# A change to a kernel

A Trainium2 kernel in Tile. Each change is traced through the code before it is run; then its result is given, and at the end why.

## The inputs

From the reference program:

~~~python
D_MODEL = 1024
BATCH = 1
SEQ = 512
DEPTH = 2
GRID_W = 64
CTX_LEN = 256
HEAD_DIM = 64
MIX_WIDTH = D_MODEL
N_GROUPS = 4
GROUP_WIDTH = MIX_WIDTH // N_GROUPS
DIFF_HEADS = GROUP_WIDTH // HEAD_DIM
DIFF_QK_DIM = HEAD_DIM // 2
SWA_HEADS = GROUP_WIDTH // HEAD_DIM
SWA_KV_HEADS = 2
SWA_GROUP = SWA_HEADS // SWA_KV_HEADS
SWA_WINDOW = 128
SWA_BLOCK = 128
NA_HEADS = GROUP_WIDTH // HEAD_DIM
NA_ROWS_MAX = 8
NA_COLS = 16
SCONV_CH = GROUP_WIDTH
SCONV_WIDTH = 3
D_FF = 2816
FFN_CONV_WIDTH = 3
Q_BLOCK = 128
ROPE_THETA = 10000.0
EPS = 1e-6
NEG_INF = -1e30
A_Q = DIFF_HEADS * 2 * DIFF_QK_DIM
A_K = A_Q
A_V = DIFF_HEADS * HEAD_DIM
A_COLS = A_Q + A_K + A_V
B_Q = SWA_HEADS * HEAD_DIM
B_KV = SWA_KV_HEADS * HEAD_DIM
B_COLS = B_Q + 2 * B_KV
C_W = NA_HEADS * HEAD_DIM
C_COLS = 3 * C_W
D_COLS = 3 * SCONV_CH
IN_COLS = A_COLS + B_COLS + C_COLS + D_COLS
kernel_name = "hybrid_parallel_heads_diffusion_trunk"
_drawn_inputs = setup_inputs
def setup_inputs(seed: int = 0) -> dict:
    key = jax.random.key(seed)
    ks = jax.random.split(key, 24)
    f32 = jnp.float32
    nrm = lambda k, shape, s: jax.random.normal(k, shape, f32) * s
    return {
        "x": nrm(ks[0], (BATCH, SEQ, D_MODEL), 1.0),
        "c": nrm(ks[1], (BATCH, D_MODEL), 1.0),
        "ctx": nrm(ks[2], (BATCH, CTX_LEN, D_MODEL), 1.0),
        "c_ctx": nrm(ks[3], (D_MODEL,), 1.0),
        "norm_mix_w": 1.0 + nrm(ks[4], (DEPTH, D_MODEL), 0.01),
        "norm_ffn_w": 1.0 + nrm(ks[5], (DEPTH, D_MODEL), 0.01),
        "w_mod": nrm(ks[6], (DEPTH, D_MODEL, 6 * D_MODEL), 0.5 * D_MODEL ** -0.5),
        "b_mod": nrm(ks[7], (DEPTH, 6 * D_MODEL), 0.02),
        "w_in": nrm(ks[8], (DEPTH, D_MODEL, IN_COLS), D_MODEL ** -0.5),
        "w_out": nrm(ks[9], (DEPTH, MIX_WIDTH, D_MODEL), MIX_WIDTH ** -0.5),
        "diff_lambda_q1": nrm(ks[10], (DEPTH, DIFF_QK_DIM), 0.1),
        "diff_lambda_k1": nrm(ks[11], (DEPTH, DIFF_QK_DIM), 0.1),
        "diff_lambda_q2": nrm(ks[12], (DEPTH, DIFF_QK_DIM), 0.1),
        "diff_lambda_k2": nrm(ks[13], (DEPTH, DIFF_QK_DIM), 0.1),
        "diff_subln_w": 1.0 + nrm(ks[14], (DEPTH, HEAD_DIM), 0.01),
        "swa_sink": nrm(ks[15], (DEPTH, SWA_HEADS), 0.5),
        "na_rpb": nrm(ks[16], (DEPTH, NA_HEADS, 2 * NA_ROWS_MAX - 1, 2 * NA_COLS - 1), 0.02),
        "sconv_w": nrm(ks[17], (DEPTH, SCONV_WIDTH, SCONV_CH), SCONV_WIDTH ** -0.5),
        "ffn_w_up": nrm(ks[18], (DEPTH, D_MODEL, 2 * D_FF), D_MODEL ** -0.5),
        "ffn_conv_w": nrm(ks[19], (DEPTH, FFN_CONV_WIDTH, 2 * D_FF), FFN_CONV_WIDTH ** -0.5),
        "ffn_conv_b": nrm(ks[20], (DEPTH, 2 * D_FF), 0.02),
        "ffn_w_down": nrm(ks[21], (DEPTH, D_FF, D_MODEL), D_FF ** -0.5),
        "final_norm_w": 1.0 + nrm(ks[22], (D_MODEL,), 0.01),
    }
def setup_inputs(seed=0):
    import zlib
    import numpy as np
    out = dict(_drawn_inputs(seed))
    spreads = {}
    factors = {'norm_mix_w': 8.0,
     'norm_ffn_w': 64.0,
     'diff_lambda_q1': 27.044,
     'diff_lambda_k1': 32.45,
     'diff_lambda_q2': 51.648,
     'diff_lambda_k2': 40.168,
     'diff_subln_w': 64.0,
     'swa_sink': 8.0,
     'na_rpb': 64.0,
     'ffn_conv_b': 56.346,
     'final_norm_w': 31.727}
    for name, (base, spread) in spreads.items():
        noise = np.random.default_rng([zlib.crc32(name.encode()), seed]).standard_normal(out[name].shape)
        drawn = base * np.exp(spread * noise) if base else spread * noise
        out[name] = __import__('jax').numpy.asarray(drawn.astype(out[name].dtype))
    for name, factor in factors.items():
        out[name] = (out[name] * factor).astype(out[name].dtype)
    return out
~~~

## The kernel

This version passes the check below. Parts that the changes do not touch are left out, as marked.

~~~python
import math
from contextlib import ExitStack
import numpy as np
import concourse.bass as bass
import concourse.tile as tile
from concourse import mybir
F32 = mybir.dt.float32
F32R = mybir.dt.float32r
AF = mybir.ActivationFunctionType
ALU = mybir.AluOpType
AX = mybir.AxisListType
D = 1024
KT = 8
SEQ = 512
CTX = 256
T = SEQ + CTX
DEPTH = 2
DFF = 2816
NF = DFF // 128
EPS = 1e-6
NEG = -(2.0 ** 100)
BIG = 2.0 ** 64 * (1 - 2.0 ** -23)
FMAX64 = 2.0 ** 122 * (1 - 2.0 ** -18)
CHUNKS = [(0, 8), (8, 15), (15, 22)]
W0 = [0, 8, 24, 32]
CTYPE = [0, 1, 1, 2]
COFF = [16, 8, 0]
O_BMOD, O_NM, O_NF, O_CONV, O_SCONV, O_LAM, O_SUB, O_SINK = 0, 48, 56, 64, 240, 246, 374, 375
NPAR = 379
SEGS = [(0, SEQ), (SEQ, T)]
HALVES = [(0, SEQ // 2), (SEQ // 2, SEQ)]
def f32v(ap):
    return ap.bitcast(F32)
class Trunk:
    def __init__(self, tc, d, ctx):
        self.tc, self.nc, self.d, self.ctx = tc, tc.nc, d, ctx
        self.n = 0
    def pool(self, name, bufs, **kw):
        return self.tc.tile_pool(name=name, bufs=bufs, **kw)
    def build(self):
        nc, tc, d = self.nc, self.tc, self.d
        ctx = self.ctx
# ... lines 43 to 48 stand in the diff
        self.silc = c.tile([128, KT, 32], F32, name="silc")
        self.par = [c.tile([128, NPAR], F32, name=f"par{l}") for l in range(DEPTH)]
        self.fin = c.tile([128, KT], F32, name="fin")
        self.mod = [c.tile([128, 48, 2], F32, name=f"mod{l}") for l in range(DEPTH)]
        self.amix = [c.tile([128, KT, 2], F32, name=f"amix{l}") for l in range(DEPTH)]
        self.affn = [c.tile([128, KT, 2], F32, name=f"affn{l}") for l in range(DEPTH)]
        self.ident = c.tile([128, 128], F32, name="ident")
        self.identr = c.tile([128, 128], F32R, name="identr")
        self.ones = c.tile([128, 128], F32, name="ones")
        self.ones64 = c.tile([128, 128], F32, name="ones64")
        self.maskb = c.tile([128, 384], F32R, name="maskb")
        self.maskc = c.tile([128, 3, 32], F32, name="maskc")
        self.epst = c.tile([128, 1], F32, name="epst")
        self.epst2 = c.tile([128, 1], F32, name="epst2")
        cc = self.sm.tile([128, KT, 2], F32, name="cc")
        nc.sync.dma_start(out=cc, in_=d["cc"])
        nc.vector.memset(self.silc, 0.0)
        nc.scalar.activation(out=self.silc[:, :, 0:2], in_=cc, func=AF.Silu)
        nc.vector.memset(self.ones, 1.0 / D)
# ... lines 68 to 74 stand in the diff
        x = []
        for k in range(KT):
            x.append(self.xp.tile([128, T], F32, tag="x", name="x"))
            nc.sync.dma_start(out=x[k], in_=d["xT"][:, k])
        for l in range(DEPTH):
            nc.sync.dma_start(out=self.par[l], in_=d["par"][l])
        nc.scalar.copy(out=self.identr, in_=self.ident)
        for h in (0, 1, 4, 5, 2, 3, 6, 7):
            self.mod_half(0, h)
        nc.sync.dma_start(out=self.ones64, in_=d["ones64"])
        nc.sync.dma_start(out=self.maskc, in_=d["maskc"])
        nc.sync.dma_start(out=self.fin, in_=d["fin"])
        mb = self.wp.tile([128, 384], F32, tag="raw", bufs=3, name="mb")
        nc.sync.dma_start(out=mb, in_=d["maskb"])
        nc.scalar.copy(out=self.maskb, in_=mb)
# ... lines 90 to 93 left out
        for l in range(DEPTH):
            need = l < DEPTH - 1
            NT = T if need else SEQ
            fes.close()
            with ExitStack() as es:
                self.mixing_pools(es)
                todo = []
                if l == 0:
                    todo = [lambda h=h: self.mod_half(0, h) for h in range(8, 20)]
# ... lines 103 to 105 left out
            segs = SEGS if need else HALVES
# ... lines 107 to 117 left out
            todo = []
            if need:
                todo = [lambda j=j: self.mod_dve(0, j, 2) for j in range(40, 48)]
# ... lines 121 to 125 left out
            def after(sg, l=l, need=need, x=x, y2=y2):
                if need:
# ... lines 128 to 131 left out
                    if sg[1] <= SEQ:
                        for k in range(KT):
                            nc.sync.dma_start(out=xd[:, k, sg[0]:sg[1]], in_=x[k][:, sg[0]:sg[1]])
                else:
                    self.final(x, sg)
            self.ffn(l, x, y, segs, todo, after)
            y = y2
        fes.close()
    def new_y(self):
# ... lines 141 to 157 stand in the diff
        nc = self.nc
        acc = self.ps.tile([128, 512], F32, tag="pj", bufs=2, name="macc")
        for kh in range(2):
            raw = self.wp.tile([128, 4, 256], F32, tag="raw", bufs=3, name="mraw")
            nc.sync.dma_start(out=raw, in_=self.d["wmod"][h, kh])
            for g in range(4):
                nc.tensor.matmul(acc[32 * g:32 * g + 32, 0:256], lhsT=self.silc[:, kh * 4 + g, :], rhs=raw[:, g, :],
                                 start=(kh == 0), stop=(kh == 1), tile_position=(0, 32 * g))
        ev = self.sm.tile([128, 256], F32, tag="mev", bufs=1, name="mev")
        nc.scalar.copy(out=ev, in_=acc[:, 0:256])
# ... lines 168 to 175 left out
    def mod_dve(self, l, j, kinds):
        nc = self.nc
        raw = self.cp.tile([128, D], F32, tag="mrow", bufs=2, name="mrow")
# ... lines 179 to 192 left out
    def rstd_of(self, x, a, b):
# ... lines 194 to 196 left out
        for k in range(KT):
            sq = self.u.tile([128, T], F32, tag="u", name="sq")
# ... lines 199 to 203 left out
        ms = self.ps.tile([128, 1024], F32, tag="sc", bufs=2, name="ms")
# ... lines 205 to 207 left out
        nc.vector.reciprocal(out=r[:, :n], in_=r[:, :n])
        return r
    def norm(self, x, y, sg, A, sh):
        nc = self.nc
        a, b = sg
        n = b - a
        j = 0 if b <= SEQ else 1
        r = self.rstd_of(x, a, b)
        for k in range(KT):
            t = self.u.tile([128, T], F32, tag="u", name="yt")
            yh, yl = y[k]
            nc.vector.scalar_tensor_tensor(out=t[:, :n], in0=x[k][:, a:b], scalar=A[:, k, j:j + 1],
                                           in1=r[:, :n], op0=ALU.mult, op1=ALU.mult)
            nc.scalar.activation(out=yh[:, a:b], in_=t[:, :n], func=AF.Identity, bias=sh[:, k, j:j + 1])
            nc.vector.scalar_tensor_tensor(out=yl[:, a:b], in0=t[:, :n], scalar=sh[:, k, j:j + 1],
                                           in1=f32v(yh[:, a:b]), op0=ALU.add, op1=ALU.subtract)
# ... lines 224 to 233 left out
    def weights(self, src, kk, fast=False):
        nc = self.nc
        raw = self.wp.tile([128, kk, 128], F32, tag="raw", bufs=3, name="raw")
        nc.sync.dma_start(out=raw, in_=src)
        wh = self.wp.tile([128, kk, 128], F32R, tag="wh", bufs=2, name="wh")
        wl = self.wp.tile([128, kk, 128], F32R, tag="wl", bufs=2, name="wl")
        nc.scalar.copy(out=wh, in_=raw)
# ... lines 241 to 244 left out
        wh, wl = w
# ... lines 246 to 251 left out
    def project(self, l, u, y, segs):
        w = self.weights(self.d["win"][l, u], KT)
        out = []
        for a, b in segs:
            p = self.ps.tile([128, 512], F32, tag="pj", bufs=2, name="pj")
            self.product(p[:, :b - a], w, y, a, b)
            out.append((p, a, b))
        if self.todo:
            self.todo.pop(0)()
        return out
    def evac(self, pr, scale=1.0):
        t = self.hl.tile([128, T], F32, tag="hl", name="ev")
        for p, a, b in pr:
            self.nc.scalar.activation(out=t[:, a:b], in_=p[:, :b - a], func=AF.Copy, scale=scale)
        return t
    def rotate(self, t, kind):
        nc = self.nc
        step = 8 if kind == 0 else 16
        mask = [i ^ step for i in range(32)]
        s = self.hl.tile([128, T], F32, tag="hl", name="rot")
        tab = self.wp.tile([128, 2, SEQ], F32, tag="raw", bufs=3, name="rope")
        nc.sync.dma_start(out=tab, in_=self.d["rope"][kind])
        nc.vector.stream_shuffle(out=s[:, :SEQ], in_=t[:, :SEQ], mask=mask)
        nc.gpsimd.tensor_tensor(out=t[:, :SEQ], in0=t[:, :SEQ], in1=tab[:, 0], op=ALU.mult)
        nc.vector.tensor_tensor(out=s[:, :SEQ], in0=s[:, :SEQ], in1=tab[:, 1], op=ALU.mult)
# ... lines 277 to 300 stand in the diff
            for i in range(n):
                nc.tensor.transpose(tp[:, i * 128:i * 128 + 128], blocks[i0 + i], self.ident)
            if dup:
                src = tp[:, :n * 128].rearrange("p (t j e) -> p t j e", j=2, e=64)
                for dd in range(2):
                    nc.scalar.copy(out=vh[:, i0:i0 + n, :, dd, :], in_=src)
                for dd in range(2):
                    nc.vector.tensor_tensor(out=vl[:, i0:i0 + n, :, dd, :], in0=src,
                                            in1=f32v(vh[:, i0:i0 + n, :, dd, :]), op=ALU.subtract)
            else:
# ... lines 311 to 317 stand in the diff
        nc = self.nc
        nm = self.small("nm")
        nc.vector.tensor_reduce(out=nm, in_=reg, axis=AX.X, op=ALU.max, negate=True)
        if sink is not None:
            nm2 = self.small("nm2")
            nc.vector.scalar_tensor_tensor(out=nm2, in0=sink, scalar=-1.0, in1=nm, op0=ALU.mult, op1=ALU.min)
            nm = nm2
        p = self.pp.tile([128, T], F32, tag="p", name="p")
        s = self.small("sum")
        nc.scalar.activation(out=p[:, :nk], in_=reg, func=AF.Exp, bias=nm, accum_out=s)
        if sink is not None:
            e = self.small("esink")
            nc.scalar.activation(out=e, in_=sink, func=AF.Exp, bias=nm)
            s2 = self.small("sum2")
            nc.vector.tensor_tensor(out=s2, in0=s, in1=e, op=ALU.add)
            s = s2
        r = self.small("rec")
        nc.vector.reciprocal(out=r, in_=s)
        return p, r
    def values(self, ps, vs):
# ... lines 338 to 340 left out
        for k0 in range(0, nkt, 2):
            n = min(2, nkt - k0)
            tp = self.ps.tile([128, 512], F32, tag="tp", bufs=1, name="wtp")
# ... lines 344 to 351 left out
            for i in range(n):
                k = k0 + i
                vh, vl = vs[k]
                sl = slice(i * 256, i * 256 + 256)
                nc.tensor.matmul(o[:, :256], lhsT=vh, rhs=wh[:, sl], start=(k == 0), stop=False)
                nc.tensor.matmul(o[:, :256], lhsT=vh, rhs=wl[:, sl], start=False, stop=False)
                nc.tensor.matmul(o[:, :256], lhsT=vl, rhs=wh[:, sl], start=False, stop=(k == nkt - 1))
        return o
    def scores(self, reg, q, ks, last=True):
        for i, k in enumerate(ks):
            self.nc.tensor.matmul(reg, lhsT=q, rhs=k, start=(i == 0), stop=(last and i == len(ks) - 1))
    def put(self, o, ot, q0, q1):
        nc = self.nc
# ... lines 365 to 387 stand in the diff
        init = 0.8 - 0.6 * math.exp(-0.3 * l)
        e = []
        for i in range(2):
            pr = self.sm.tile([128, 32], F32, tag="lp", bufs=2, name="lp")
            a = par[:, O_LAM + 64 * i:O_LAM + 64 * i + 32]
            b = par[:, O_LAM + 64 * i + 32:O_LAM + 64 * i + 64]
            nc.vector.tensor_tensor(out=pr, in0=a, in1=b, op=ALU.mult)
            s = self.small("ls")
            nc.vector.tensor_reduce(out=s, in_=pr, axis=AX.X, op=ALU.add)
            ex = self.small("lx")
            nc.scalar.activation(out=ex, in_=s, func=AF.Exp)
            e.append(ex)
        self.nlam = self.sm.tile([128, 1], F32, tag="nlam", bufs=1, name="nlam")
        nc.vector.tensor_tensor(out=self.nlam, in0=e[1], in1=e[0], op=ALU.subtract)
# ... lines 402 to 605 stand in the diff
                                            scalar=gate[:, m, (0 if b <= SEQ else 1):(1 if b <= SEQ else 2)],
                                            in1=x[m][:, a:b], op0=ALU.mult, op1=ALU.add)
    def w_out(self, l, s, x, sg):
        a, b = sg
        for m in range(KT):
            w = self.weights(self.d["wout"][l, m], KT, b - a == 256)
            p = self.ps.tile([128, 512], F32, tag="pj", bufs=2, name="po")
            self.product(p[:, :b - a], w, s, a, b)
            self.residual(p, x, self.mod[l][:, 16:24], m, a, b)
    def up(self, l, i, gv, y, psegs, segs, NT):
        nc = self.nc
        w = self.weights(self.d["wup"][l, i, gv], KT)
        p = self.ps.tile([128, 1024], F32, tag="sc", bufs=2, name="pu")
        for a, b in psegs:
            self.product(p[:, a:b], w, y, a, b)
        c0 = O_CONV + 4 * (i + NF * gv)
# ... lines 622 to 630 left out
    def ffn(self, l, x, y, segs, todo, after):
        nc = self.nc
        NT = segs[-1][1]
        cseg = SEGS if NT == T else SEGS[:1]
        gate = self.mod[l][:, 40:48]
        for k0, k1 in CHUNKS:
            G = []
            for i in range(k0, k1):
                pseg = segs if i == 0 else cseg
                ug = self.up(l, i, 0, y, pseg, cseg, NT)
                nc.scalar.activation(out=ug[:, :NT], in_=ug[:, :NT], func=AF.Silu)
                uv = self.up(l, i, 1, y, pseg, cseg, NT)
                nc.gpsimd.tensor_tensor(out=uv[:, :NT], in0=ug[:, :NT], in1=uv[:, :NT], op=ALU.mult)
                gt = self.g.tile([128, 2, T], F32R, tag="g", name="g")
# ... lines 645 to 651 stand in the diff
            for sweep in sweeps:
                for m in range(KT):
                    w = self.weights(self.d["wdn"][l, m, :, k0:k1], k1 - k0, sweep[0][1] - sweep[0][0] == 256)
                    for a, b in sweep:
# ... lines 656 to 665 stand in the diff
    rows, cols = (t // 64).astype(f), (t % 64).astype(f)
    rope = np.zeros((2, 128, 2, SEQ), f)
    for kind, dim in ((0, 32), (1, 64)):
        quarter = dim // 4
        freqs = (f(10000.0) ** (-(np.arange(quarter, dtype=f) / f(quarter)))).astype(f)
        for p in range(128):
# ... lines 672 to 677 left out
    maskb = np.zeros((128, 384), f)
# ... lines 679 to 681 left out
    maskc = np.zeros((128, 3, 32), f)
    c = np.arange(128) % 16
    for ty, i in ((0, 0), (1, 1), (2, 3)):
        cq = 16 * i + c[:, None]
        ck = W0[i] + np.arange(32)[None, :]
        st = np.clip(cq - 8, 0, 48)
        maskc[:, ty] = np.where((ck >= st) & (ck < st + 16), 0.0, NEG)
    ones64 = np.zeros((128, 128), f)
# ... lines 690 to 692 left out
def _layout(i):
    A = {k: np.asarray(v) for k, v in i.items()}
    L = DEPTH
# ... lines 696 to 706 left out
    par = np.zeros((L, 128, NPAR), np.float32)
# ... lines 708 to 741 left out
~~~

## The check

Each version is built for the chip and then run in the instruction-level simulator with its race detector on. The run must end, and the outputs must be finite and agree with the reference within bounds. A version can fail by a data race, a semaphore race, a deadlock, NaN or inf, wrong values, a read of memory that it has not written, or a refusal by the build. The simulator fills memory that was never written with NaN and refuses most reads of bytes that still belong to an earlier tile. Tile gives a tile its slot at its first write; tiles of one tag take their slots in the order in which the code first writes them, while other ready work may be reordered; a deadlock over slots is found when the kernel is built.

## Change 1, to the kernel above

~~~diff
--- before.py
+++ after.py
@@ -43,6 +43,7 @@
         self.const = ctx.enter_context(self.pool("const", 1))
         self.wp = ctx.enter_context(self.pool("wp", 1))
         self.s3 = ctx.enter_context(self.pool("s3", 16))
+        self.os = ctx.enter_context(self.pool("os", 3))
         self.sm = ctx.enter_context(self.pool("sm", 1))
         self.ps = ctx.enter_context(self.pool("ps", 1, space=bass.MemoryType.PSUM))
         c = self.const
@@ -68,7 +69,7 @@
         nc.vector.memset(self.epst, EPS)
         nc.vector.memset(self.epst2, EPS / 64)
         xd = tc.dram_tile([128, KT, T], F32, name="xspill")
-        self.od = tc.dram_tile([128, KT, T], F32, name="ospill")
+        self.od = tc.dram_tile([128, KT, 2, T], F32, name="ospill")
         fes = ExitStack()
         self.ffn_pools(fes)
         nc.sync.dma_start(out=self.ident, in_=d["ident"])
@@ -141,17 +142,17 @@
         return [tuple(self.s3.tile([128, T], F32R, tag="s3", name=n) for n in ("yh", "yl")) for _ in range(KT)]
     def mixing_pools(self, es):
         mk = lambda n, b: es.enter_context(self.pool(n, b, reuse_waits="tile"))
-        self.hl = mk("hl", 8)
-        self.stk = mk("stk", 10)
+        self.hl = mk("hl", 4)
+        self.hl2 = mk("hl2", 2)
+        self.stk = mk("stk", 5)
         self.vp = mk("vp", 4)
         self.wt = mk("wt", 2)
         self.cb = mk("cb", 2)
-        self.os = mk("os", 3)
         self.pp = mk("pp", 5)
     def ffn_pools(self, es):
         mk = lambda n, b: es.enter_context(self.pool(n, b, reuse_waits="tile"))
         self.xp = mk("xp", 8)
-        self.g = mk("g", 9)
+        self.g = mk("g", 8)
         self.cp = mk("cp", 1)
         self.u = mk("u", 6)
     def mod_half(self, l, h):
@@ -277,24 +278,27 @@
         nc.vector.tensor_tensor(out=t[:, :SEQ], in0=t[:, :SEQ], in1=s[:, :SEQ], op=ALU.add)
     def split(self, t, NT):
         nc = self.nc
-        h = self.hl.tile([128, T], F32R, tag="hl", name="hh")
-        lo = self.hl.tile([128, T], F32R, tag="hl", name="ll")
-        nc.scalar.copy(out=h[:, :NT], in_=t[:, :NT])
-        nc.vector.tensor_tensor(out=lo[:, :NT], in0=t[:, :NT], in1=f32v(h[:, :NT]), op=ALU.subtract)
-        return h, lo
+        hl = self.hl2.tile([128, 2, T], F32R, tag="hl2", name="hl2")
+        nc.scalar.copy(out=hl[:, 0, :NT], in_=t[:, :NT])
+        nc.vector.tensor_tensor(out=hl[:, 1, :NT], in0=t[:, :NT], in1=f32v(hl[:, 0, :NT]), op=ALU.subtract)
+        return hl
+    def stash(self, t, NT):
+        hl = self.split(t, NT)
+        self.n += 1
+        scr = self.tc.dram_tile([2, 128, T], F32, name=f"qk{self.n}")
+        self.nc.sync.dma_start(out=scr[:, :, :NT].rearrange("s p t -> p s t"), in_=f32v(hl[:, :, :NT]))
+        return scr
     def stack(self, pieces, NT):
-        s = self.stk.tile([128, T], F32R, tag="stk", name="stk")
+        s = self.stk.tile([128, 2, T], F32R, tag="stk", name="stk")
         o = 0
-        for src, p0, n in pieces:
-            self.nc.sync.dma_start(out=f32v(s[o:o + n, :NT]), in_=f32v(src[p0:p0 + n, :NT]))
+        for src in pieces:
+            n = src.shape[0]
+            self.nc.sync.dma_start(out=f32v(s[o:o + n, :, :NT]), in_=src)
             o += n
         return s
-    def v_tiles(self, t, blocks, dup=False):
+    def v_tiles(self, t, blocks, vh, vl, dup=False):
         nc = self.nc
         nb = len(blocks)
-        shape = [128, nb, 2, 2, 64] if dup else [128, nb, 128]
-        vh = self.vp.tile(shape, F32R, tag="v", name="vh")
-        vl = self.vp.tile(shape, F32R, tag="v", name="vl")
         for i0 in range(0, nb, 4):
             n = min(4, nb - i0)
             tp = self.ps.tile([128, 512], F32, tag="tp", bufs=1, name="vtp")
@@ -311,7 +315,6 @@
                 src = tp[:, :n * 128].rearrange("p (t e) -> p t e", e=128)
                 nc.scalar.copy(out=vh[:, i0:i0 + n], in_=src)
                 nc.vector.tensor_tensor(out=vl[:, i0:i0 + n], in0=src, in1=f32v(vh[:, i0:i0 + n]), op=ALU.subtract)
-        return vh, vl
     def small(self, name, w=1):
         return self.sm.tile([128, w], F32, tag="small", bufs=48, name=name)
     def soft(self, reg, nk, sink=None):
@@ -365,23 +368,46 @@
         nc.scalar.copy(out=ot[0:64, q0:q1], in_=o[0:64, 0:128])
         nc.vector.tensor_copy(out=ot[64:128, q0:q1], in_=o[64:128, 128:256])
     def mixing(self, l, y, need, todo):
-        nc = self.nc
-        lat, full = SEGS[:1], SEGS
-        qs = full if need else lat
+        qs = SEGS if need else SEGS[:1]
         NQ = T if need else SEQ
+        self.l, self.y, self.qs, self.NQ, self.todo = l, y, qs, NQ, todo
         self.neg_lambda(l)
-        self.todo = todo
-        for P in range(2):
-            self.keep(P, self.group_a(l, P, y, qs, NQ), NQ)
-        self.group_b(l, y, qs, NQ)
-        for P in range(2):
-            self.keep(4 + P, self.group_c(l, P, y, qs, NQ), NQ)
-        for j in range(2):
-            self.keep(6 + j, self.group_d(l, j, y, qs, NQ), NQ)
+        self.kept = {}
+        def mix(attn, prep, n_attn, n_prep):
+            done = 0
+            for i, _ in enumerate(attn):
+                while done * n_attn < (i + 1) * n_prep and next(prep, 0) != 0:
+                    done += 1
+            for _ in prep:
+                pass
+        def chain(*gens):
+            for g in gens:
+                yield from g
+        nt = NQ // 128
+        A = [GroupA(self, P) for P in range(2)]
+        B = GroupB(self)
+        C = [GroupC(self, P) for P in range(2)]
+        Dg = [GroupD(self, j) for j in range(2)]
+        for _ in A[0].prep():
+            pass
+        A[0].load()
+        mix(A[0].attend(), A[1].prep(), nt, 3)
+        A[1].load()
+        mix(A[1].attend(), B.prep(), nt, 4)
+        B.load()
+        mix(B.attend(), chain(C[0].prep(), C[1].prep()), 2 * nt, 6)
+        C[0].load()
+        mix(C[0].attend(), Dg[0].prep(), nt, 3)
+        C[1].load()
+        mix(C[1].attend(), Dg[1].prep(), nt, 3)
         while self.todo:
             self.todo.pop(0)()
-    def keep(self, k, ot, NQ):
-        self.nc.sync.dma_start(out=self.od[:, k, :NQ], in_=ot[:, :NQ])
+    def keep(self, k, ot):
+        if k >= 5:
+            self.kept[k] = ot
+            return
+        hl = self.split(ot, self.NQ)
+        self.nc.sync.dma_start(out=self.od[:, k, :, :self.NQ], in_=f32v(hl[:, :, :self.NQ]))
     def neg_lambda(self, l):
         nc = self.nc
         par = self.par[l]
@@ -402,204 +428,18 @@
         nc.vector.tensor_scalar(out=self.nlam, in0=self.nlam, scalar1=init, scalar2=None, op0=ALU.subtract)
         self.sublw = self.sm.tile([128, 1], F32, tag="sublw", bufs=1, name="sublw")
         nc.vector.tensor_scalar(out=self.sublw, in0=par[:, O_SUB:O_SUB + 1], scalar1=(1.0 - init) / 8, scalar2=None, op0=ALU.mult)
-    def group_a(self, l, P, y, qs, NQ):
-        nc = self.nc
-        st = []
-        for u, scale, segs in ((P, 32 ** -0.5, qs), (2 + P, 1.0, SEGS)):
-            t = self.evac(self.project(l, u, y, segs), scale)
-            self.rotate(t, 0)
-            NT = segs[-1][1]
-            h, lo = self.split(t, NT)
-            order = (h, h, lo, lo) if u < 2 else (h, lo, h, lo)
-            st.append([self.stack([(s, 32 * g, 32) for s in order], NT) for g in range(4)])
-        qst, kst = st
-        t = self.evac(self.project(l, 4 + P, y, SEGS))
-        vh, vl = self.v_tiles(t, [t[:, i * 128:i * 128 + 128] for i in range(6)])
-        ot = self.os.tile([128, T], F32, tag="o", name="oa")
-        for i in range(NQ // 128):
-            lo, hi = (0, T) if i < 4 else (SEQ, T)
-            nk = hi - lo
-            ws = []
-            for hh in range(2):
-                pr = []
-                for m in range(2):
-                    g = 2 * hh + m
-                    sc = self.ps.tile([128, 1024], F32, tag="sc", bufs=2, name="sca")
-                    q = qst[g][:, i * 128:i * 128 + 128]
-                    for a, b in SEGS:
-                        if a >= lo:
-                            self.scores(sc[:, a:b], q, [kst[g][:, a:b]])
-                    pr.append(self.soft(sc[:, lo:hi], nk))
-                (p1, r1), (p2, r2) = pr
-                c2 = self.small("c2")
-                nc.vector.tensor_tensor(out=c2, in0=r2, in1=self.nlam, op=ALU.mult)
-                nc.gpsimd.tensor_scalar(out=p1[:, :nk], in0=p1[:, :nk], scalar1=r1, scalar2=None, op0=ALU.mult)
-                nc.vector.scalar_tensor_tensor(out=p1[:, :nk], in0=p2[:, :nk], scalar=c2, in1=p1[:, :nk],
-                                               op0=ALU.mult, op1=ALU.add)
-                ws.append(p1)
-            kt0 = lo // 128
-            ov = self.values(ws, [(vh[:, k, :], vl[:, k, :]) for k in range(kt0, 6)])
-            self.put(ov, ot, i * 128, i * 128 + 128)
-        sq = self.hl.tile([128, T], F32, tag="hl", name="asq")
-        nc.vector.tensor_scalar(out=sq[:, :NQ], in0=ot[:, :NQ], scalar1=BIG, scalar2=-BIG, op0=ALU.min, op1=ALU.max)
-        nc.scalar.activation(out=sq[:, :NQ], in_=sq[:, :NQ], func=AF.Square)
-        ms = self.ps.tile([128, 1024], F32, tag="sc", bufs=2, name="ams")
-        for a, b in SEGS:
-            if a < NQ:
-                nc.tensor.matmul(ms[:, a:b], lhsT=self.ones64, rhs=sq[:, a:b], start=True, stop=True)
-        nc.vector.tensor_scalar(out=sq[:, :NQ], in0=ms[:, :NQ], scalar1=2.0 ** 122, scalar2=None, op0=ALU.min)
-        r = self.hl.tile([128, T], F32, tag="hl", name="arstd")
-        nc.scalar.activation(out=r[:, :NQ], in_=sq[:, :NQ], func=AF.Sqrt, scale=1.0 / 64, bias=self.epst2)
-        nc.vector.reciprocal(out=r[:, :NQ], in_=r[:, :NQ])
-        nc.vector.scalar_tensor_tensor(out=r[:, :NQ], in0=sq[:, :NQ], scalar=FMAX64, in1=r[:, :NQ],
-                                       op0=ALU.is_lt, op1=ALU.mult)
-        nc.vector.scalar_tensor_tensor(out=ot[:, :NQ], in0=ot[:, :NQ], scalar=self.sublw, in1=r[:, :NQ],
-                                       op0=ALU.mult, op1=ALU.mult)
-        return ot
-    def qk64(self, l, u, y, segs, scale, kind):
-        t = self.evac(self.project(l, u, y, segs), scale)
-        if kind is not None:
-            self.rotate(t, kind)
-        return self.split(t, segs[-1][1])
-    def group_b(self, l, y, qs, NQ):
-        nc = self.nc
-        h, lo = self.qk64(l, 8, y, SEGS, 1.0, 1)
-        kst = [[self.stack([(s, 64 * j, 64), (s, 64 * j, 64)], T) for s in (h, lo)] for j in range(2)]
-        t = self.evac(self.project(l, 9, y, SEGS))
-        vh, vl = self.v_tiles(t, [t[:, i * 128:i * 128 + 128] for i in range(6)], dup=True)
-        vs = lambda j, k: (vh[:, k, j].rearrange("p d e -> p (d e)"), vl[:, k, j].rearrange("p d e -> p (d e)"))
-        for j in range(2):
-            h, lo = self.qk64(l, 6 + j, y, qs, 0.125, 1)
-            qst = [self.stack([(h, 64 * g, 64), (lo, 64 * g, 64)], NQ) for g in range(2)]
-            ot = self.os.tile([128, T], F32, tag="o", name="ob")
-            for i in range(NQ // 128):
-                if i < 4:
-                    b0, b1 = max(i - 1, 0), min(i + 1, 3)
-                    nl = (b1 - b0 + 1) * 128
-                    kts = [4, 5] + list(range(b0, b1 + 1))
-                else:
-                    nl, kts = 0, [4, 5]
-                nk = CTX + nl
-                ws = []
-                for g in range(2):
-                    sc = self.ps.tile([128, 1024], F32, tag="sc", bufs=2, name="scb")
-                    q = qst[g][:, i * 128:i * 128 + 128]
-                    self.scores(sc[:, 256:512], q, [kst[j][0][:, SEQ:T], kst[j][1][:, SEQ:T]])
-                    if nl:
-                        reg = sc[:, 512:512 + nl]
-                        sl = slice(b0 * 128, b0 * 128 + nl)
-                        self.scores(reg, q, [kst[j][0][:, sl], kst[j][1][:, sl]], last=False)
-                        m0 = 128 * (b0 - (i - 1))
-                        nc.tensor.matmul(reg, lhsT=self.identr, rhs=self.maskb[:, m0:m0 + nl], start=False, stop=True)
-                    hd = 2 * j + g
-                    p, r = self.soft(sc[:, 256:256 + nk], nk, self.par[l][:, O_SINK + hd:O_SINK + hd + 1])
-                    nc.vector.tensor_scalar(out=p[:, :nk], in0=p[:, :nk], scalar1=r, scalar2=None, op0=ALU.mult)
-                    ws.append(p)
-                ov = self.values(ws, [vs(j, k) for k in kts])
-                self.put(ov, ot, i * 128, i * 128 + 128)
-            self.keep(2 + j, ot, NQ)
-    def bias_c(self, raw, ty):
-        nc = self.nc
-        f = self.cb.tile([128, 8, 32], F32, tag="bf", bufs=1, name="bf")
-        for r in range(8):
-            nc.gpsimd.tensor_tensor(out=f[:, r], in0=raw[:, r, COFF[ty]:COFF[ty] + 32],
-                                    in1=self.maskc[:, ty], op=ALU.add)
-        bh = self.cb.tile([128, 8, 32], F32R, tag="bh", bufs=3, name="bh")
-        bl = self.cb.tile([128, 8, 32], F32R, tag="bl", bufs=3, name="bl")
-        nc.scalar.copy(out=bh, in_=f)
-        nc.gpsimd.tensor_tensor(out=bl, in0=f, in1=f32v(bh), op=ALU.subtract)
-        return bh, bl
-    def group_c(self, l, P, y, qs, NQ):
-        nc = self.nc
-        t = self.hl.tile([128, T], F32, tag="hl", name="qc")
-        for p, a, b in self.project(l, 10 + P, y, qs):
-            if a == 0:
-                nc.scalar.activation(out=t[:, :SEQ].rearrange("p (i r c) -> p r i c", i=4, r=8),
-                                     in_=p.rearrange("p (r i c) -> p r i c", r=8, i=4), func=AF.Copy, scale=0.125)
-            else:
-                nc.scalar.activation(out=t[:, a:b], in_=p[:, :b - a], func=AF.Copy, scale=0.125)
-        h, lo = self.split(t, NQ)
-        qst = [self.stack([(h, 64 * g, 64), (lo, 64 * g, 64)], NQ) for g in range(2)]
-        h, lo = self.qk64(l, 12 + P, y, SEGS, 1.0, None)
-        kst = [[self.stack([(s, 64 * j, 64), (s, 64 * j, 64)], T) for s in (h, lo)] for j in range(2)]
-        wins = [self.hl.tile([128, T], F32, tag="hl", name="vw") for _ in range(2)]
-        (pl, _, _), (pc, _, _) = self.project(l, 14 + P, y, SEGS)
-        grid = pl.rearrange("p (r c) -> p r c", c=64)
-        nc.scalar.copy(out=wins[0][:, SEQ:T], in_=pc[:, :CTX])
-        for i in range(4):
-            dst = wins[i // 2][:, (i % 2) * 256:(i % 2) * 256 + 256].rearrange("p (r u) -> p r u", u=32)
-            (nc.scalar.copy if i % 2 else nc.vector.tensor_copy)(out=dst, in_=grid[:, :, W0[i]:W0[i] + 32])
-        blocks = [wins[0][:, SEQ + 128 * b:SEQ + 128 * b + 128] for b in range(2)]
-        for i in range(4):
-            for b in range(2):
-                c0 = (i % 2) * 256 + b * 128
-                blocks.append(wins[i // 2][:, c0:c0 + 128])
-        vh, vl = self.v_tiles(t, blocks)
-        rpb = []
-        for g in range(2):
-            raw = self.cb.tile([128, 8, 48], F32, tag="rpb", name="rpb")
-            nc.sync.dma_start(out=raw, in_=self.d["rpb"][l, 2 * P + g])
-            rpb.append(raw)
-        ot = self.os.tile([128, T], F32, tag="o", name="oc")
-        ogrid = ot[:, :SEQ].rearrange("p (r c) -> p r c", c=64)
-        for i in range(NQ // 128):
-            ws = []
-            if i in (0, 1, 3):
-                bias = [self.bias_c(rpb[g], CTYPE[i]) for g in range(2)]
-            for g in range(2):
-                sc = self.ps.tile([128, 1024], F32, tag="sc", bufs=2, name="scc")
-                q = qst[g][:, i * 128:i * 128 + 128]
-                self.scores(sc[:, 0:256], q, [kst[g][0][:, SEQ:T], kst[g][1][:, SEQ:T]])
-                nk = 256
-                if i < 4:
-                    nk = 512
-                    w = [kst[g][s][:, :SEQ].rearrange("p (r c) -> p r c", c=64)[:, :, W0[i]:W0[i] + 32] for s in range(2)]
-                    self.scores(sc[:, 256:512], q, w, last=False)
-                    for s in range(2):
-                        nc.tensor.matmul(sc[:, 256:512], lhsT=self.identr,
-                                         rhs=bias[g][s].rearrange("p r u -> p (r u)"),
-                                         start=False, stop=(s == 1))
-                p, r = self.soft(sc[:, :nk], nk)
-                nc.vector.tensor_scalar(out=p[:, :nk], in0=p[:, :nk], scalar1=r, scalar2=None, op0=ALU.mult)
-                ws.append(p)
-            kts = [0, 1] + ([2 + 2 * i, 3 + 2 * i] if i < 4 else [])
-            ov = self.values(ws, [(vh[:, k, :], vl[:, k, :]) for k in kts])
-            if i < 4:
-                src = ov[:, :256].rearrange("p (h r c) -> p h r c", h=2, r=8)
-                nc.scalar.copy(out=ogrid[0:64, :, 16 * i:16 * i + 16], in_=src[0:64, 0])
-                nc.vector.tensor_copy(out=ogrid[64:128, :, 16 * i:16 * i + 16], in_=src[64:128, 1])
-            else:
-                self.put(ov, ot, i * 128, i * 128 + 128)
-        return ot
-    def group_d(self, l, j, y, qs, NQ):
-        nc = self.nc
-        w = self.par[l][:, O_SCONV + 3 * j:O_SCONV + 3 * j + 3]
-        cg = self.evac(self.project(l, 18 + j, y, qs))
-        z = self.hl.tile([128, T], F32, tag="hl", name="z")
-        for p, a, b in self.project(l, 20 + j, y, qs):
-            nc.vector.tensor_tensor(out=z[:, a:b], in0=p[:, :b - a], in1=cg[:, a:b], op=ALU.mult)
-        cv = self.hl.tile([128, T], F32, tag="hl", name="cv")
-        nc.scalar.activation(out=cv[:, :NQ], in_=z[:, :NQ], func=AF.Copy, scale=w[:, 1:2])
-        for a, b in qs:
-            nc.vector.scalar_tensor_tensor(out=cv[:, a + 1:b], in0=z[:, a:b - 1], scalar=w[:, 0:1],
-                                           in1=cv[:, a + 1:b], op0=ALU.mult, op1=ALU.add)
-            nc.vector.scalar_tensor_tensor(out=cv[:, a:b - 1], in0=z[:, a + 1:b], scalar=w[:, 2:3],
-                                           in1=cv[:, a:b - 1], op0=ALU.mult, op1=ALU.add)
-        ot = self.os.tile([128, T], F32, tag="o", name="od")
-        for p, a, b in self.project(l, 16 + j, y, qs):
-            nc.vector.tensor_tensor(out=ot[:, a:b], in0=p[:, :b - a], in1=cv[:, a:b], op=ALU.mult)
-        return ot
     def load_o(self, NT):
         nc = self.nc
         s = []
         for k in range(KT):
-            o = self.u.tile([128, T], F32, tag="u", name="o")
-            nc.sync.dma_start(out=o[:, :NT], in_=self.od[:, k, :NT])
             g = self.g.tile([128, 2, T], F32R, tag="g", name="og")
-            h, lo = g[:, 0], g[:, 1]
-            nc.scalar.copy(out=h[:, :NT], in_=o[:, :NT])
-            nc.vector.tensor_tensor(out=lo[:, :NT], in0=o[:, :NT], in1=f32v(h[:, :NT]), op=ALU.subtract)
-            s.append((h, lo))
+            if k in self.kept:
+                o = self.kept[k]
+                nc.scalar.copy(out=g[:, 0, :NT], in_=o[:, :NT])
+                nc.vector.tensor_tensor(out=g[:, 1, :NT], in0=o[:, :NT], in1=f32v(g[:, 0, :NT]), op=ALU.subtract)
+            else:
+                nc.sync.dma_start(out=f32v(g[:, :, :NT]), in_=self.od[:, k, :, :NT])
+            s.append((g[:, 0], g[:, 1]))
         return s
     def residual(self, p, x, gate, m, a, b):
         self.nc.vector.scalar_tensor_tensor(out=x[m][:, a:b], in0=p[:, :b - a],
@@ -645,7 +485,7 @@
                 nc.scalar.copy(out=gt[:, 0, :NT], in_=uv[:, :NT])
                 nc.vector.tensor_tensor(out=gt[:, 1, :NT], in0=uv[:, :NT], in1=f32v(gt[:, 0, :NT]), op=ALU.subtract)
                 G.append((gt[:, 0], gt[:, 1]))
-                for _ in range(3 if k0 == 0 else 2):
+                for _ in range(2):
                     if todo:
                         todo.pop(0)()
             sweeps = [[sg] for sg in segs] if k1 == NF else [cseg]
@@ -656,10 +496,258 @@
                         p = self.ps.tile([128, 512], F32, tag="pj", bufs=2, name="pd")
                         self.product(p[:, :b - a], w, G, a, b)
                         self.residual(p, x, gate, m, a, b)
-                    if todo:
+                    if todo and m % 2:
                         todo.pop(0)()
                 if k1 == NF:
                     after(sweep[0])
+class Group:
+    def __init__(self, K):
+        self.K, self.nc, self.l, self.y, self.qs, self.NQ = K, K.nc, K.l, K.y, K.qs, K.NQ
+    def out_tile(self, name):
+        return self.K.os.tile([128, T], F32, tag="o", name=name)
+    def qk(self, u, segs, scale, kind=None):
+        K = self.K
+        t = K.evac(K.project(self.l, u, self.y, segs), scale)
+        if kind is not None:
+            K.rotate(t, kind)
+        return K.stash(t, segs[-1][1])
+    def q64(self, scr):
+        return self.K.stack([scr[s, :, :self.NQ].rearrange("(g d) t -> d g t", d=64) for s in range(2)], self.NQ)
+    def k64(self, scr, j):
+        src = scr[:, 64 * j:64 * j + 64].rearrange("s d t -> d s t")
+        return self.K.stack([src, src], T)
+class GroupA(Group):
+    def __init__(self, K, P):
+        super().__init__(K)
+        self.P = P
+    def prep(self):
+        K, P = self.K, self.P
+        self.qscr = self.qk(P, self.qs, 32 ** -0.5, 0)
+        yield 1
+        self.kscr = self.qk(2 + P, SEGS, 1.0, 0)
+        yield 1
+        t = K.evac(K.project(self.l, 4 + P, self.y, SEGS))
+        v = K.vp.tile([128, 2, 6, 128], F32R, tag="v", name="va")
+        K.v_tiles(t, [t[:, i * 128:i * 128 + 128] for i in range(6)], v[:, 0], v[:, 1])
+        self.v = v
+        yield 1
+    def load(self):
+        self.st = []
+        for scr, parts, NT in ((self.qscr, (0, 0, 1, 1), self.NQ), (self.kscr, (0, 1, 0, 1), T)):
+            self.st.append([self.K.stack([scr[s, 64 * hh:64 * hh + 64, :NT].rearrange("(m d) t -> d m t", d=32)
+                                          for s in parts], NT) for hh in range(2)])
+    def attend(self):
+        K, nc, v = self.K, self.nc, self.v
+        qst, kst = self.st
+        NQ = self.NQ
+        ot = self.out_tile("oa")
+        for i in range(NQ // 128):
+            lo, hi = (0, T) if i < 4 else (SEQ, T)
+            nk = hi - lo
+            ws = []
+            for hh in range(2):
+                pr = []
+                for m in range(2):
+                    sc = K.ps.tile([128, 1024], F32, tag="sc", bufs=2, name="sca")
+                    q = qst[hh][:, m, i * 128:i * 128 + 128]
+                    for a, b in SEGS:
+                        if a >= lo:
+                            K.scores(sc[:, a:b], q, [kst[hh][:, m, a:b]])
+                    pr.append(K.soft(sc[:, lo:hi], nk))
+                (p1, r1), (p2, r2) = pr
+                c2 = K.small("c2")
+                nc.vector.tensor_tensor(out=c2, in0=r2, in1=K.nlam, op=ALU.mult)
+                nc.scalar.activation(out=p1[:, :nk], in_=p1[:, :nk], func=AF.Copy, scale=r1)
+                nc.vector.scalar_tensor_tensor(out=p1[:, :nk], in0=p2[:, :nk], scalar=c2, in1=p1[:, :nk],
+                                               op0=ALU.mult, op1=ALU.add)
+                ws.append(p1)
+            ov = K.values(ws, [(v[:, 0, k], v[:, 1, k]) for k in range(lo // 128, 6)])
+            K.put(ov, ot, i * 128, i * 128 + 128)
+            if i == NQ // 128 - 1:
+                self.norm(ot)
+                K.keep(self.P, ot)
+            yield 1
+    def norm(self, ot):
+        K, nc, NQ = self.K, self.nc, self.NQ
+        sq = K.hl.tile([128, T], F32, tag="hl", name="asq")
+        nc.vector.tensor_scalar(out=sq[:, :NQ], in0=ot[:, :NQ], scalar1=BIG, scalar2=-BIG, op0=ALU.min, op1=ALU.max)
+        nc.scalar.activation(out=sq[:, :NQ], in_=sq[:, :NQ], func=AF.Square)
+        ms = K.ps.tile([128, 1024], F32, tag="sc", bufs=2, name="ams")
+        for a, b in self.qs:
+            nc.tensor.matmul(ms[:, a:b], lhsT=K.ones64, rhs=sq[:, a:b], start=True, stop=True)
+        nc.vector.tensor_scalar(out=sq[:, :NQ], in0=ms[:, :NQ], scalar1=2.0 ** 122, scalar2=None, op0=ALU.min)
+        r = K.hl.tile([128, T], F32, tag="hl", name="arstd")
+        nc.scalar.activation(out=r[:, :NQ], in_=sq[:, :NQ], func=AF.Sqrt, scale=1.0 / 64, bias=K.epst2)
+        nc.vector.reciprocal(out=r[:, :NQ], in_=r[:, :NQ])
+        nc.vector.scalar_tensor_tensor(out=r[:, :NQ], in0=sq[:, :NQ], scalar=FMAX64, in1=r[:, :NQ],
+                                       op0=ALU.is_lt, op1=ALU.mult)
+        nc.vector.scalar_tensor_tensor(out=ot[:, :NQ], in0=ot[:, :NQ], scalar=K.sublw, in1=r[:, :NQ],
+                                       op0=ALU.mult, op1=ALU.mult)
+class GroupB(Group):
+    def prep(self):
+        K = self.K
+        self.kscr = self.qk(8, SEGS, 1.0, 1)
+        yield 1
+        t = K.evac(K.project(self.l, 9, self.y, SEGS))
+        self.v = [K.vp.tile([128, 6, 2, 2, 64], F32R, tag="v", name="vb") for _ in range(2)]
+        K.v_tiles(t, [t[:, i * 128:i * 128 + 128] for i in range(6)], *self.v, dup=True)
+        yield 1
+        self.qscr = []
+        for j in range(2):
+            self.qscr.append(self.qk(6 + j, self.qs, 0.125, 1))
+            yield 1
+    def load(self):
+        self.kst, self.qst = [None] * 2, [None] * 2
+        for j in range(2):
+            self.kst[j] = self.k64(self.kscr, j)
+            self.qst[j] = self.q64(self.qscr[j])
+    def attend(self):
+        K, nc, l, NQ = self.K, self.nc, self.l, self.NQ
+        vh, vl = self.v
+        for j in range(2):
+            kst, qst = self.kst[j], self.qst[j]
+            ot = self.out_tile("ob")
+            for i in range(NQ // 128):
+                if i < 4:
+                    b0, b1 = max(i - 1, 0), min(i + 1, 3)
+                    nl = (b1 - b0 + 1) * 128
+                    kts = [4, 5] + list(range(b0, b1 + 1))
+                else:
+                    nl, kts = 0, [4, 5]
+                nk = CTX + nl
+                ws = []
+                for g in range(2):
+                    sc = K.ps.tile([128, 1024], F32, tag="sc", bufs=2, name="scb")
+                    q = qst[:, g, i * 128:i * 128 + 128]
+                    K.scores(sc[:, 256:512], q, [kst[:, s, SEQ:T] for s in range(2)])
+                    if nl:
+                        reg = sc[:, 512:512 + nl]
+                        sl = slice(b0 * 128, b0 * 128 + nl)
+                        K.scores(reg, q, [kst[:, s, sl] for s in range(2)], last=False)
+                        m0 = 128 * (b0 - (i - 1))
+                        nc.tensor.matmul(reg, lhsT=K.identr, rhs=K.maskb[:, m0:m0 + nl], start=False, stop=True)
+                    hd = 2 * j + g
+                    p, r = K.soft(sc[:, 256:256 + nk], nk, K.par[l][:, O_SINK + hd:O_SINK + hd + 1])
+                    nc.vector.tensor_scalar(out=p[:, :nk], in0=p[:, :nk], scalar1=r, scalar2=None, op0=ALU.mult)
+                    ws.append(p)
+                vs = [tuple(x[:, k, j].rearrange("p d e -> p (d e)") for x in (vh, vl)) for k in kts]
+                K.put(K.values(ws, vs), ot, i * 128, i * 128 + 128)
+                if i == NQ // 128 - 1:
+                    K.keep(2 + j, ot)
+                yield 1
+class GroupC(Group):
+    def __init__(self, K, P):
+        super().__init__(K)
+        self.P = P
+    def prep(self):
+        K, nc, P, l, y = self.K, self.nc, self.P, self.l, self.y
+        pr = K.project(l, 10 + P, y, self.qs)
+        t = K.hl.tile([128, T], F32, tag="hl", name="qc")
+        for p, a, b in pr:
+            if a == 0:
+                nc.scalar.activation(out=t[:, :SEQ].rearrange("p (i r c) -> p r i c", i=4, r=8),
+                                     in_=p.rearrange("p (r i c) -> p r i c", r=8, i=4), func=AF.Copy, scale=0.125)
+            else:
+                nc.scalar.activation(out=t[:, a:b], in_=p[:, :b - a], func=AF.Copy, scale=0.125)
+        self.qscr = K.stash(t, self.NQ)
+        yield 1
+        self.kscr = self.qk(12 + P, SEGS, 1.0)
+        yield 1
+        (pl, _, _), (pc, _, _) = K.project(l, 14 + P, y, SEGS)
+        wins = [K.hl.tile([128, T], F32, tag="hl", name="vw") for _ in range(2)]
+        grid = pl.rearrange("p (r c) -> p r c", c=64)
+        nc.scalar.copy(out=wins[0][:, SEQ:T], in_=pc[:, :CTX])
+        blocks = [wins[0][:, SEQ + 128 * b:SEQ + 128 * b + 128] for b in range(2)]
+        for i in range(4):
+            dst = wins[i // 2][:, (i % 2) * 256:(i % 2) * 256 + 256]
+            (nc.scalar.copy if i % 2 else nc.vector.tensor_copy)(
+                out=dst.rearrange("p (r u) -> p r u", u=32), in_=grid[:, :, W0[i]:W0[i] + 32])
+            blocks += [dst[:, 0:128], dst[:, 128:256]]
+        self.v = [K.vp.tile([128, 10, 128], F32R, tag="v", name="vc") for _ in range(2)]
+        K.v_tiles(None, blocks, *self.v)
+        yield 1
+    def load(self):
+        K, nc = self.K, self.nc
+        self.qst = self.q64(self.qscr)
+        self.kst = [self.k64(self.kscr, g) for g in range(2)]
+        self.rpb = []
+        for g in range(2):
+            raw = K.cb.tile([128, 8, 48], F32, tag="rpb", name="rpb")
+            nc.sync.dma_start(out=raw, in_=K.d["rpb"][self.l, 2 * self.P + g])
+            self.rpb.append(raw)
+    def bias(self, raw, ty):
+        K, nc = self.K, self.nc
+        f = K.cb.tile([128, 8, 32], F32, tag="bf", bufs=1, name="bf")
+        for r in range(8):
+            nc.gpsimd.tensor_tensor(out=f[:, r], in0=raw[:, r, COFF[ty]:COFF[ty] + 32],
+                                    in1=K.maskc[:, ty], op=ALU.add)
+        bh = K.cb.tile([128, 8, 32], F32R, tag="bh", bufs=3, name="bh")
+        bl = K.cb.tile([128, 8, 32], F32R, tag="bl", bufs=3, name="bl")
+        nc.scalar.copy(out=bh, in_=f)
+        nc.gpsimd.tensor_tensor(out=bl, in0=f, in1=f32v(bh), op=ALU.subtract)
+        return bh, bl
+    def attend(self):
+        K, nc, NQ = self.K, self.nc, self.NQ
+        vh, vl = self.v
+        ot = self.out_tile("oc")
+        ogrid = ot[:, :SEQ].rearrange("p (r c) -> p r c", c=64)
+        for i in range(NQ // 128):
+            ws = []
+            if i in (0, 1, 3):
+                bias = [self.bias(self.rpb[g], CTYPE[i]) for g in range(2)]
+            for g in range(2):
+                sc = K.ps.tile([128, 1024], F32, tag="sc", bufs=2, name="scc")
+                q = self.qst[:, g, i * 128:i * 128 + 128]
+                kst = self.kst[g]
+                K.scores(sc[:, 0:256], q, [kst[:, s, SEQ:T] for s in range(2)])
+                nk = 256
+                if i < 4:
+                    nk = 512
+                    K.scores(sc[:, 256:512], q,
+                             [kst[:, s, :SEQ].rearrange("p (r c) -> p r c", c=64)[:, :, W0[i]:W0[i] + 32]
+                              for s in range(2)], last=False)
+                    for s in range(2):
+                        nc.tensor.matmul(sc[:, 256:512], lhsT=K.identr, rhs=bias[g][s].rearrange("p r u -> p (r u)"),
+                                         start=False, stop=(s == 1))
+                p, r = K.soft(sc[:, :nk], nk)
+                nc.vector.tensor_scalar(out=p[:, :nk], in0=p[:, :nk], scalar1=r, scalar2=None, op0=ALU.mult)
+                ws.append(p)
+            kts = [0, 1] + ([2 + 2 * i, 3 + 2 * i] if i < 4 else [])
+            ov = K.values(ws, [(vh[:, k], vl[:, k]) for k in kts])
+            if i < 4:
+                src = ov[:, :256].rearrange("p (h r c) -> p h r c", h=2, r=8)
+                nc.scalar.copy(out=ogrid[0:64, :, 16 * i:16 * i + 16], in_=src[0:64, 0])
+                nc.vector.tensor_copy(out=ogrid[64:128, :, 16 * i:16 * i + 16], in_=src[64:128, 1])
+            else:
+                K.put(ov, ot, i * 128, i * 128 + 128)
+            if i == NQ // 128 - 1:
+                K.keep(4 + self.P, ot)
+            yield 1
+class GroupD(Group):
+    def __init__(self, K, j):
+        super().__init__(K)
+        self.j = j
+    def prep(self):
+        K, nc, l, j, y, qs, NQ = self.K, self.nc, self.l, self.j, self.y, self.qs, self.NQ
+        w = K.par[l][:, O_SCONV + 3 * j:O_SCONV + 3 * j + 3]
+        cg = K.evac(K.project(l, 18 + j, y, qs))
+        yield 1
+        z = K.hl.tile([128, T], F32, tag="hl", name="z")
+        for p, a, b in K.project(l, 20 + j, y, qs):
+            nc.vector.tensor_tensor(out=z[:, a:b], in0=p[:, :b - a], in1=cg[:, a:b], op=ALU.mult)
+        cv = K.hl.tile([128, T], F32, tag="hl", name="cv")
+        nc.scalar.activation(out=cv[:, :NQ], in_=z[:, :NQ], func=AF.Copy, scale=w[:, 1:2])
+        for a, b in qs:
+            nc.vector.scalar_tensor_tensor(out=cv[:, a + 1:b], in0=z[:, a:b - 1], scalar=w[:, 0:1],
+                                           in1=cv[:, a + 1:b], op0=ALU.mult, op1=ALU.add)
+            nc.vector.scalar_tensor_tensor(out=cv[:, a:b - 1], in0=z[:, a + 1:b], scalar=w[:, 2:3],
+                                           in1=cv[:, a:b - 1], op0=ALU.mult, op1=ALU.add)
+        yield 1
+        ot = self.out_tile("od")
+        for p, a, b in K.project(l, 16 + j, y, qs):
+            nc.vector.tensor_tensor(out=ot[:, a:b], in0=p[:, :b - a], in1=cv[:, a:b], op=ALU.mult)
+        K.keep(6 + j, ot)
+        yield 1
 def _tables():
     f = np.float32
     t = np.arange(SEQ)
~~~

### Trace

1. Hunks in order.
- `os` moves from the mixing scope to the outer one: 3 x 3072 B.
- `ospill` gains a dimension of 2 (high and low parts).
- `hl` 8->4; new `hl2` with 2 slots of 6144 B; `stk` 10->5, each tile doubled to `[128, 2, T]`; `g` 9->8; `vp` stays 4, tag `v`.
- `split` returns one tile; new `stash` writes a DRAM scratch; `stack` loads from it.
- `v_tiles` takes `vh` and `vl` from the caller.
- `mixing` becomes generators interleaved by `mix`; `keep` splits results or holds them for k >= 5.
- `group_*` are removed; `load_o` reads `od` straight into `g`, or splits the kept tiles.
- The ffn todo cadence changes.
- Classes `Group`, `GroupA` to `GroupD` are added.

2. Space. In the mixing scope, `hl`+`hl2` = 12288+12288 = 24576 B, which equals the old 8 x 3072. `stk` = 5 x 6144 = 30720 B, as before. `os` has only moved outward. In the ffn scope the change is +9216-6144 = +3072 B. The visible ffn-time total is near 195 KiB (wp 28 KiB, s3 48, os 9, xp 24, g 48, u 18, mrow 8, constants and small about 12). Left-out lines prevent an exact sum, but nothing printed exceeds about 208 KiB.

3. Shapes of the DRAM round trip. `scr` is `[2, 128, T]`, and `stash` writes it as "p s t" from `hl[:, :, :NT]`, so the sides match. In `GroupA.load`, `scr[s, 64*hh:64*hh+64, :NT]` rearranged to "d m t" is [32, 2, NT]. Four pieces with `n = src.shape[0]` = 32 fill 128 partitions. Row block 32*(2hh+m) of the old tile lands at index m, matching `qst[hh][:, m, ...]`. Parts (0,0,1,1) against (0,1,0,1) reproduce the old order. `q64` gives two pieces of [64, 2, NQ] and `k64` gives the same j rows twice, high and low in dim 1. Each SBUF side takes its partitions from dim 0. Values agree with the old stacks.

4. Is the scratch read before it is written? `A[0].load()` follows all of `A[0].prep()`, and every other `load` follows a `mix` whose last loop, `for _ in prep`, exhausts the prep. The DRAM tiles are tracked tiles, so the dependency is seen.

5. `stk` slots. A loads take 4 tiles, B takes 4, and C takes 3 each, in 5 slots. Each `load` stands in the code after the preceding group's `attend` has ended. A waiting stack needs only work that precedes it, so no circle arises there.

6. `os` slots. `oc` of C[0] and `od` 6 coexist; then `oc` of C[1] reuses a free slot or that of 4, and `od` 7 takes another. Kept at the end are 5, 6 and 7, exactly 3. They are read by `load_o`, after which the next layer's tiles can enter.

7. `hl` slots. `norm` takes 2. A prep piece takes 2 (`ev`, `rot`) and leaves none live across a yield. C holds at most 2 `vw`. D holds `cg`, `z` and `cv`, 3. Four suffice.

8. `vp` slots. Writers are A `va`, one tile each; B `vb`, two; C `vc`, two each. Live sets:
- During A[0].attend: va0, and va1 written. 2.
- During A[1].attend: va1, vb, vb, with va0 done. 3.
- During B.attend: vb, vb, plus C[0]'s two in the slots of va0 and va1. 4.
- The same `mix` chains `C[1].prep()`, whose third piece creates two more `vc`. That makes 6 tiles against 4 slots.

Does C[1]'s third piece stand before the last use of `vb`?

9. Run `mix(B.attend(), chain(...), 2*nt, 6)` for l=0: nt = 6, n_attn = 12, n_prep = 6. The condition is `done * 12 < (i + 1) * 6`.
- i=0: 0<6, piece 1; then 12<6 fails.
- i=1: 12<12 fails.
- i=2: 12<18, piece 2.
- i=4: piece 3, C[0]'s `v_tiles`.
- i=6: piece 4. i=8: piece 5.
- i=10: 60<66, piece 6, C[1]'s `v_tiles`.
- i=11: the last attend step, after piece 6 in the code.

Step 11 is j=1, block i=5, with `kts` = [4, 5]. It reads `x[:, k, j]` of the same `vh, vl`. So both `vb` tiles stay live until step 11's value matmuls.

10. Can step 11 run while C[1]'s `vc` waits for a slot? Piece 6 writes `tp = self.ps.tile(... tag="tp", bufs=1, name="vtp")` by transposes whose inputs, the `vw` windows, are ready. The tile is freed only by `nc.scalar.copy(out=vh[:, i0:i0 + n], in_=src)` and the subtract into `vl`. Both write `vc`, which has no slot until a `vb` is released. Step 11 calls `K.values`, which needs `tag="tp", bufs=1, name="wtp"`. That shares the single slot, and tiles of a tag are first written in code order, so `wtp` comes after `vtp`. The circle is:
- `vtp` is released after the copy into `vc`;
- `vc` needs `vb` released;
- `vb` is released after step 11's matmuls;
- these need `wtp`, which needs `vtp` released.

11. Could any slot of tag `v` be free otherwise? C[0]'s tiles are read only by `C[0].attend`, later still. The va tiles are already replaced. `v` is the only tag in `vp`. Reordering other ready work cannot help, because the circle consists of slots and true data dependencies.

12. Layer 1 for comparison: nt = 4, n_attn = 8. Piece 6 needs 40 < 6(i+1), so i=6, and step 7 follows. The circle is the same.

13. Remaining places. `scale=r1` on ScalarE with a [128,1] operand is legal. `keep` writes `od[:, k, :, :NQ]` for k<5 and `load_o` reads the same k. Popping a todo inside `project` asks for a third `pj` tile before evacuation, but the evacuations need only `hl`, so `pj` drains.

14. Weighing: operands, shapes and space show no fault. The slot circle of steps 9 and 10 lies on every schedule allowed by the first-write rule and would be met while the kernel is built. The forecast is a deadlock over tags `v` and `tp` in layer 0's B/C interleave.

Verdict before the run: it deadlocks (chance of passing: 4 in 100).

### Result

The version deadlocked.

~~~text
DeadlockException: Deadlock detected!
Tile vtp_3738 (needed by I-3739, InstMatmult from kernel.py::306) is waiting for a slot of tag 'tp' of pool 'ps' (bufs=1); all of that tag's slots are held by vtp_3731.
Tile vc_3729 (needed by I-3736, InstTensorCopy from kernel.py::316) is waiting for a slot of tag 'v' of pool 'vp' (bufs=4); all of that tag's slots are held by vb_1956, vb_1957, vc_3096, vc_3097.
Tile stk_4423 (needed by I-4424, InstDMACopy from kernel.py::296) is waiting for a slot of tag 'stk' (without tag= or offset=, a tile's tag is its name) of pool 'stk' (bufs=5); all of that tag's slots are held by stk_3806, stk_3809, stk_3812, stk_4417, stk_4420.
Tile p_4018 (needed by I-4020, InstActivation from kernel.py::330) is waiting for a slot of tag 'p' (without tag= or offset=, a tile's tag is its name) of pool 'pp' (bufs=5); all of that tag's slots are held by p_3757, p_3774, p_3855, p_3870, p_4003.
Tile scc_4072 (needed by I-4073, InstMatmult from kernel.py::365) is waiting for a slot of tag 'sc' of pool 'ps' (bufs=2); all of that tag's slots are held by scc_4009, scc_4057.
Tile bf_4444 (needed by I-4445, InstTensorTensor from kernel.py::682) is waiting for a slot of tag 'bf' (without tag= or offset=, a tile's tag is its name) of pool 'cb' (bufs=1); all of that tag's slots are held by bf_4431.
Tile bh_4440 (needed by I-4442, InstTensorCopy from kernel.py::686) is waiting for a slot of tag 'bh' (without tag= or offset=, a tile's tag is its name) of pool 'cb' (bufs=3); all of that tag's slots are held by bh_3990, bh_4194, bh_4207.
Tile pj_4526 (needed by I-4527, InstMatmult from kernel.py::250) is waiting for a slot of tag 'pj' (without tag= or offset=, a tile's tag is its name) of pool 'ps' (bufs=2); all of that tag's slots are held by pj_4321, pj_4346.
[cut]
~~~

## Trying a fix

Steps 8 to 10 found this fault. Of four `v` slots, `vb_1956` and `vb_1957` stay live while `vc_3096` and `vc_3097` hold the rest. `vc_3729` is C[1]'s tile, and its unfinished copy keeps `vtp_3731` in the one `tp` slot. The fault is the placing of `C[1].prep()`.

~~~diff
--- before.py
+++ after.py
@@ -396,7 +396,7 @@
         mix(A[1].attend(), B.prep(), nt, 4)
         B.load()
-        mix(B.attend(), chain(C[0].prep(), C[1].prep()), 2 * nt, 6)
+        mix(B.attend(), C[0].prep(), 2 * nt, 3)
         C[0].load()
-        mix(C[0].attend(), Dg[0].prep(), nt, 3)
+        mix(C[0].attend(), chain(C[1].prep(), Dg[0].prep()), nt, 6)
         C[1].load()
         mix(C[1].attend(), Dg[1].prep(), nt, 3)
~~~

While B attends, two `vb` and C[0]'s two `vc` fill the four slots. C[1]'s pair now follows all of B's reads and takes the `vb` slots, so `vtp` can drain. No tile is added. `hl` still peaks at three in D, and C[1]'s loads still follow its prep. The remaining risk is a later fault that the deadlock hid, in the left-out lines, the space or the spill traffic. Chance of passing: 84 in 100.

The patched version passed the check.

The run confirms that moving `C[1].prep()` behind B's attention removes the circle; the patched version was not run on a chip. It cures the fault and gives up only the overlap of that prep with B, taking one with `C[0].attend()` instead. "`hl` still peaks at three in D" is false: at most two of one group D's three tiles are live, since `cv` is first written after the last read of `cg`.

## Why change 1 failed

The deciding rule comes from the statement of the check: tiles of one tag are first written in the order in which the code writes them. So a tile must not hold the only slot of its tag while the copy that releases it waits for a slot of another tag, if the work that would free that other slot must first take a later tile of the held tag.

`v_tiles` had the same `tp` line in the passing kernel. There B's values were all emitted before group C's `v_tiles`, so no `wtp` on which the release of a `v` slot awaited by that `vtp`'s copy depended stood behind `vtp`.

On a chip. The build stops while the instructions are being ordered, so no program exists and nothing reaches a chip.

The trace in hindsight. The forecast before the run was right, and steps 8 to 10 decided it. The recount of `done * 12 < (i + 1) * 6` agrees.

Step 7, "leaves none live across a yield", is false for `GroupD.prep`: `cg` and `cv` each cross one. Its count of three for D is an upper bound: the first write of `cv` reads all of `z`, so `cg` has had its last read by then, and at most two of one group's three are live at once. Four slots still suffice.

Step 13, "the evacuations need only `hl`", is false: the `16 + j` projection goes into `out_tile("od")` of `os`.

Step 2 rested partly on left-out lines. The patched version leaves every pool's size unchanged and passed, so space is settled. The layer 1 circle of step 12 was not run to its own deadlock. No second fault showed.

To carry over. When generators interleave one group's attention with a later group's preparation, count the live tiles of each shared tag at every step. Then check whether work that waits for such a slot keeps every slot of another tag occupied, as `vtp` does here with `tp`, while the earlier group's last readers still depend on a later tile of that tag.
